# A change to a kernel

A Trainium2 kernel in raw Bass for eight cores. Each change is traced through the code before it is run; then its result is given, and at the end why.

## The inputs

From the reference program:

~~~python
D_MODEL = 2048
BATCH = 1
SEQ = 16384
DEPTH = 1
MIX_WIDTH = D_MODEL
A_HEAD_DIM = 128
A_WIDTH = MIX_WIDTH // 2
A_HEADS = A_WIDTH // A_HEAD_DIM
A_PATTERNS = ((128, 1), (512, 4), (2048, 16))
B_HEAD_DIM = 64
B_WIDTH = MIX_WIDTH - A_WIDTH
B_HEADS = B_WIDTH // B_HEAD_DIM
B_KV_HEADS = 2
B_GROUP = B_HEADS // B_KV_HEADS
B_KV_WIDTH = B_KV_HEADS * B_HEAD_DIM
B_WINDOW = 128
IN_WIDTH = 3 * A_WIDTH + B_WIDTH + 2 * B_KV_WIDTH
FF_MULTIPLE = 256
D_FF = ((8 * D_MODEL + 3 * FF_MULTIPLE - 1) // (3 * FF_MULTIPLE)) * FF_MULTIPLE
BLOCK = 128
ROPE_THETA = 10000.0
ALPHA = (2 * DEPTH) ** 0.25
BETA = (8 * DEPTH) ** -0.25
LN_EPS = 1e-5
RMS_EPS = 1e-6
kernel_name = "hymba_dilated_sinkswa_deepnorm_swiglu"
def setup_inputs(seed: int = 0) -> dict:
    key = jax.random.key(seed)
    ks = jax.random.split(key, 14)
    f32 = jnp.float32
    x = jax.random.normal(ks[0], (BATCH, SEQ, D_MODEL), f32)
    col_scale = jnp.asarray(np.concatenate([
        np.ones(2 * A_WIDTH, np.float32), np.full(A_WIDTH, BETA, np.float32),
        np.ones(B_WIDTH + B_KV_WIDTH, np.float32), np.full(B_KV_WIDTH, BETA, np.float32)]))
    w_in = jax.random.normal(ks[1], (DEPTH, D_MODEL, IN_WIDTH), f32) * (D_MODEL ** -0.5) * col_scale
    b_in = 0.02 * jax.random.normal(ks[2], (DEPTH, IN_WIDTH), f32)
    sinks = 0.5 * jax.random.normal(ks[3], (DEPTH, B_HEADS), f32)
    g_mix_a = 1.0 + 0.02 * jax.random.normal(ks[4], (DEPTH, A_WIDTH), f32)
    g_mix_b = 1.0 + 0.02 * jax.random.normal(ks[5], (DEPTH, B_WIDTH), f32)
    w_out = jax.random.normal(ks[6], (DEPTH, MIX_WIDTH, D_MODEL), f32) * (MIX_WIDTH ** -0.5) * BETA
    ln1_g = 1.0 + 0.02 * jax.random.normal(ks[7], (DEPTH, D_MODEL), f32)
    ln1_b = 0.02 * jax.random.normal(ks[8], (DEPTH, D_MODEL), f32)
    w_up = jax.random.normal(ks[9], (DEPTH, D_MODEL, 2 * D_FF), f32) * (D_MODEL ** -0.5) * BETA
    w_down = jax.random.normal(ks[10], (DEPTH, D_FF, D_MODEL), f32) * (D_FF ** -0.5) * BETA
    ln2_g = 1.0 + 0.02 * jax.random.normal(ks[11], (DEPTH, D_MODEL), f32)
    ln2_b = 0.02 * jax.random.normal(ks[12], (DEPTH, D_MODEL), f32)
    return {"x": x, "w_in": w_in, "b_in": b_in, "sinks": sinks, "g_mix_a": g_mix_a,
            "g_mix_b": g_mix_b, "w_out": w_out, "ln1_g": ln1_g, "ln1_b": ln1_b,
            "w_up": w_up, "w_down": w_down, "ln2_g": ln2_g, "ln2_b": ln2_b}
~~~

## The kernel

This version passes the check below. Parts that the changes do not touch are left out, as marked.

~~~python
import math
from contextlib import ExitStack
import numpy as np
import concourse.bass as bass
import concourse.mybir as mybir
from concourse.bass_utils import run_bass_kernel_spmd
F32 = mybir.dt.float32
BF16 = mybir.dt.bfloat16
AF = mybir.ActivationFunctionType
ALU = mybir.AluOpType
NCORES = 8
S = 16384
# ... lines 13 to 21 left out
TS = 512
NT = TOK // TS
ROW = 1024
HALO = 66
class Prog:
    def __init__(self, eng):
        self.eng = eng
        self.passed = {}
    def wait_ge(self, sem, value):
        if value > self.passed.get(sem, 0):
            self.passed[sem] = value
            self.eng.wait_ge(sem, value)
def projection_tiles():
    out = [("k0", i, tt) for tt in range(4) for i in range(8)]
    out += [("v0", g, m) for g in range(2) for m in range(16)]
    out += [("kh", 0, 0), ("vh", 0, 0)]
    out += [("kb", 0, tt) for tt in range(4)] + [("vb", 0, tt) for tt in range(4)]
    out += [("q", j, tt) for j in range(8) for tt in range(4)]
    out += [("v1", g, m) for g in range(2) for m in range(16)]
    out += [("k1", i, tt) for i in range(8) for tt in range(4)]
    return out
TILES = projection_tiles()
NO = {t: n for n, t in enumerate(TILES)}
TURNED = ("k0", "kh", "kb", "q", "k1")
VALUES = ("v0", "v1")
def running(kinds):
    out, c = [], 0
    for t in TILES:
        c += t[0] in kinds
        out.append(c)
    return out
# ... lines 53 to 58 stand in the diff
    if kind == "k0":
        return a, 1
    if kind in ("kh", "kb"):
        return 3, 2
    if kind in ("vh", "vb"):
        return 4, 2
    if kind == "q":
        return Q_SLOT[a]
    if kind == "k1":
        return K_SLOT[a]
    return (7 + a, 2 - a) if a < 2 else (a % 2, 5 + a // 2)
TOGETHER = (8, 9, 10, 11)
def bank_of(n):
    return 3 + n - 8 if n in TOGETHER else n % 2 if n < 168 else 1 - n % 2
def before_of(n):
    if n in TOGETHER:
        return -1
    return n - 6 if n in (12, 13) else n - 2 if n < 168 else 167
LEAD, STEPS_B = 25, 64
ATT_B = [0] * 104
for si_ in range(STEPS_B):
    ATT_B[LEAD + (si_ + 1) * (95 - LEAD) // STEPS_B - 1] += 1
FIRST_B = [sum(ATT_B[:k]) for k in range(105)]
def step_b(si):
    return si // 32, (si % 32) // 2, si % 2 == 0
SQ_B = [172 + j for j in range(8)]
SQ_A = [180 + j for j in range(8)]
SUM_A = [186 + j // 3 for j in range(8)]
# ... lines 87 to 97 left out
def build(debug=False):
# ... lines 99 to 125 left out
    with stack:
        ARENA_EL = 106400
        arena = stack.enter_context(nc.sbuf_tensor("arena", [128, ARENA_EL], BF16))
        PB = [stack.enter_context(nc.psum_tensor("pb%d" % i, [128, 512], F32)) for i in range(7)]
        PT = stack.enter_context(nc.psum_tensor("pt", [128, 1024], BF16))
        banks = [PB[i][:, :] for i in range(7)] + [PT[:, :].bitcast(F32)]
        def sem(name):
            return stack.enter_context(nc.semaphore(name))
        def sems(name, n):
            return [sem("%s%d" % (name, i)) for i in range(n)]
        def at(o, n, dty):
            nel = n * (2 if dty == F32 else 1)
            assert o + nel <= ARENA_EL, (o, nel)
            v = arena[:, o:o + nel]
            return v.bitcast(F32) if dty == F32 else v
        cur = {"o": 0}
        def take(n, dty):
            ap = at(cur["o"], n, dty)
            cur["o"] = (cur["o"] + n * (2 if dty == F32 else 1) + 15) // 16 * 16
            return ap
        def ring(n, dty, count):
            return [take(n, dty) for i in range(count)]
        cst = take(4 * 128, BF16)
        IDENT, PERMA, PERMB, ONES = (cst[:, i * 128:(i + 1) * 128] for i in range(4))
        binb = take(NCH_IN, F32)
        gmix = take(KC, F32)
        lnp = take(4 * KC, F32).rearrange("p (a b) -> p a b", a=4)
        lnp_flat = lnp.rearrange("p a b -> p (a b)")
        esink = take(8, F32)
        h_base = cur["o"]
        cur["o"] += 2560
# ... lines 157 to 162 stand in the diff
        ropeA = ring(1024, F32, 4)
        o_w = cur["o"]
        wsl = ring(KC * 128, BF16, 5)
        t1 = ring(512, F32, 2)
        t2 = take(512, F32)
        o_bva = cur["o"]
        bva = take(1024, F32)
        kbh = take(128, BF16)
        vbh = take(128, BF16)
        yro = ring(512, BF16, 4)
        o_h = cur["o"]
        xh = [[take(KC * 256, BF16) for i in range(2)] for t_ in range(4)]
        wsl += [at(o_rb + i * 2048, 2048, BF16) for i in range(4)]
        vw_rb = at(o_rb, KC * 512, BF16)
        vw_x3 = at(o_rb + 8192 + 3 * KC * 512, KC * 512, BF16)
        vw_w = at(o_w, KC * 512, BF16)
        spill_k = [at(o_rb + 8192 + 2 * KC * 512 + i * 512, 512, BF16) for i in range(16)]
        spill_v = [at(o_w + i * 512, 512, BF16) for i in range(12)]
        spill_o = [at(o_h + 4096 + i * 512, 512, BF16) for i in range(8)]
        halo_x = at(o_h, 4 * KC * 512, BF16).rearrange("p (t k c) -> p t k c", t=4, k=KC)
        cur["o"] = o_h
        kTB = take(TOK, BF16)
        vTB = take(TOK, BF16)
        cur["o"] += 4096
        q4 = []
        for g in range(2):
            q4.append(take(4 * TOK, BF16))
            cur["o"] += 640 if g == 0 else 0
# ... lines 191 to 201 left out
        k1 = [take(17 * 128, BF16), at(o_bva, 17 * 128, BF16)]
        maskA = at(o_w + 2 * KC * 128, 12 * 512, BF16)
        qa = [at(h_base + i * 512, 512, BF16) for i in range(2)]
        rs_first = [vblk[0][:, i * 1024:(i + 1) * 1024].bitcast(F32) for i in range(2)]
        psum = [[at(h_base + 1024 + (3 * i + j) * 512, 512, BF16) for j in range(3)] for i in range(2)]
        cur["o"] = h_base + FC * ROW
# ... lines 208 to 213 left out
        acc = [[at(o_r8 + (2 * h + i) * ROW, TS, F32) for i in range(2)] for h in range(2)]
# ... lines 215 to 221 left out
        rq = accb + [at(o_ab + 1024 + 10240 + i * TS, TS, BF16) for i in range(2)]
        sq4 = sq + zb
        tmp1 = at(o_ab, TS, F32)
        o_w2 = cur["o"]
        w2 = ring(FC * 128, BF16, 2) + [at(o_wk, FC * 128, BF16)]
        mc = [[at(o_w2 + FC * 128 + (2 * h + i) * ROW, TS, F32) for i in range(2)] for h in range(2)]
        o_x = cur["o"]
        zacc = at(o_x - 3072, TS, F32)
        zcast = [at(o_x - 2048 + i * TS, TS, BF16) for i in range(2)]
        xt = [ring(TS, BF16, KC) for t in range(2)]
        zr = ring(TS, F32, KC)
        zx = [at(o_x + i * ROW, TS, F32) for i in range(KC)]
        sq1 = take(TS, F32)
        za = zr + [at(h_base + i * ROW, TS, F32) for i in range(4)]
        hrow = [at(h_base + (f + 12) % FC * ROW, 2 * TS, BF16) for f in range(FC)]
        yt_o = (h_base + 4 * ROW, o_w2)
        yt = [[at(o + c * TS, TS, BF16) for c in range(KC)] for o in yt_o]
        wo = [at(h_base + (12 + 2 * n) * ROW, KC * 128, BF16) for n in range(KC)]
        wv = [at(h_base + (20 + 4 * i) * ROW, KC * 256, BF16) for i in range(2)]
        o_z = o_x + 2 * KC * TS
        a11, a12, a21, a22 = (at(o_x + i * 4096, 4096, BF16) for i in range(4))
        s1, s2, s5 = (at(o_z + i * ROW, 4096, BF16) for i in (12, 8, 4))
        s6, s7 = a21, a12
        u1, u6 = (at(o_sg + i * ROW, 1024, BF16) for i in range(2))
        u3, u4, u7 = (at(o_xr + i * ROW, 1024, BF16) for i in range(3))
        c22 = [at(o_r8 + i * ROW, TS, F32) for i in range(2)]
        m2s, c11 = (at(o_r8 + i * ROW, TS, F32) for i in (2, 3))
        g21 = xr[3]
        zrow = [at(h_base + i * ROW, TS, F32) for i in range(12)]
        w_in, xh_in, xo_in = sems("w_in", 9), [sems("xh_in%d_" % t, 2) for t in range(4)], sems("xo_in", 4)
        ropeA_in, ropeB_in = sems("ropeA_in", 4), sems("ropeB_in", 4)
        cst_in, binb_in, bva_in, small_in = sem("cst_in"), sem("binb_in"), sem("bva_in"), sem("small_in")
        vx3_in, vrb_in, vww_in = sem("vx3_in"), sem("vrb_in"), sem("vww_in")
        maskA_in, maskB_in = sem("maskA_in"), sem("maskB_in")
        k0_out, v0_out, o_out = sems("k0_out", 4), sems("v0_out", 3), sems("o_out", 2)
        ysB_out, yro_out = sems("ysB_out", 2), sems("yro_out", 4)
        kT_in, v_in = sems("kT_in", 2), sems("v_in", 2)
        y_in, wo_in, xr_in = sems("y_in", 4), sems("wo_in", 4), sems("xr_in", 4)
# ... lines 260 to 266 stand in the diff
        q_full, q_dve, k1_set = sem("q_full"), sem("q_dve"), sem("k1_set")
        sa_full, sa_exp, sa_mask, pv_full = sem("sa_full"), sem("sa_exp"), sem("sa_mask"), sem("pv_full")
        la_inv, ya_set = sem("la_inv"), sem("ya_set")
        qa_set, ps_set, l_full = sem("qa_set"), sem("ps_set"), sem("l_full")
        sqa_set, ss_full, rt_set, sc_set = (sem(n) for n in ("sqa_set", "ss_full", "rt_set", "sc_set"))
        o_full, z_set, st_set, st_full = (sem(n) for n in ("o_full", "z_set", "st_set", "st_full"))
        zs_set, zs_full = sem("zs_set"), sem("zs_full")
        fin_dve, fin_act, ln1_dve, x_set = (sem(n) for n in ("fin_dve", "fin_act", "ln1_dve", "x_set"))
        m_full, copy_set, comb_set, us_set = (sem(n) for n in ("m_full", "copy_set", "comb_set", "us_set"))
        xs_dve, xs_pool, gate_set, h_set = (sem(n) for n in ("xs_dve", "xs_pool", "gate_set", "h_set"))
        dn_full, r_set, zz_set, zsq_set, acc_set = (sem(n) for n in ("dn_full", "r_set", "zz_set", "zsq_set", "acc_set"))
        cast_set, tot_full, ln2_dve, ln2_act, ln2_pool, mc_set = (
            sem(n) for n in ("cast_set", "tot_full", "ln2_dve", "ln2_act", "ln2_pool", "mc_set"))
        pe, act, dve, pool, sp = Prog(nc.tensor), Prog(nc.scalar), Prog(nc.vector), Prog(nc.gpsimd), Prog(nc.sync)
        scale_a, scale_b = 1.0 / math.sqrt(128.0), 1.0 / math.sqrt(64.0)
        def x_cols(half, tt, kc, lo, hi):
            if half == 0:
                return xh[tt][kc // 8][:, (kc % 8) * 512 + lo:(kc % 8) * 512 + hi]
            return xo[tt][:, kc * 512 + lo:kc * 512 + hi]
        def by_block(t, tt):
            return t.rearrange("p (b c i) -> p c b i", b=16, c=4)[:, tt, :, :]
        def by4(t):
            return t.rearrange("p (m a) -> p a m", a=4)
        def like(ap, dst):
            return ap if len(dst.shape) == 2 else ap.rearrange("p (a b) -> p a b", a=dst.shape[1])
        def turned_to(n):
            kind, a, b = TILES[n]
            if kind == "k0":
                return spill_k[(8 * b + a) % 16]
            if kind == "k1":
                return spill_o[(4 * a + b) % 8]
            if kind == "kh":
                return kbh
            if kind == "kb":
# ... lines 301 to 303 left out
        sB = [banks[3], banks[4], banks[7]]
        sA, QA = [banks[3], banks[4], banks[7]], [banks[0], banks[2]]
        OA, LA = [banks[5], banks[1]], banks[6]
        def turn_bank(n):
            return banks[2] if n < 168 else banks[6]
        def segments(u):
            r, i = u // 6, u % 6
            h, k = r // 4, r % 4
            kt = kT[h % 2]
            own, halo, blk = kt[:, TOK:2 * TOK], kt[:, 0:TOK], k1[h % 2]
            p2 = lambda j: own[:, 512 * k + 128 * j:512 * k + 128 * j + 128] if j >= 0 else halo[:, 512 * k + 384:512 * k + 512]
            p3 = lambda t, a: by4(t[:, 512 * k:512 * k + 512])[:, a, :]
            p1 = lambda b: blk[:, 128 * (b + 1):128 * (b + 2)]
            if i == 0:
                return [(p2(-1), 33 + k, 0, 128, ("c", 0)), (p2(0), 17 + 4 * k, 128, 256, ("c", 0)),
                        (p2(1), 17 + 4 * k + 1, 384, 128, ("c", 128))]
            if i == 1:
                return [(p2(1), 17 + 4 * k + 1, 0, 128, ("c", 256)), (p2(2), 17 + 4 * k + 2, 128, 256, ("c", 256)),
                        (p2(3), 17 + 4 * k + 3, 384, 128, ("c", 384))]
            if i in (2, 3):
                v0 = (37 if i == 2 else 53) + 4 * k
                return [(p3(halo if i == 2 else own, a), v0 + a, 128 * a, 128, ("a", a)) for a in range(4)]
            b0 = 0 if i == 4 else 8
            segs = [(p1(b0 - 1), b0, 0, 32, ("c", 32 * b0))]
            segs += [(p1(b), b + 1, 32 + 64 * (b - b0), 64, ("c", 32 * b)) for b in range(b0, b0 + 7)]
            return segs + [(p1(b0 + 7), b0 + 8, 480, 32, ("c", 32 * (b0 + 7)))]
        def query_view(t, where, n):
            return by4(t)[:, where[1], :] if where[0] == "a" else t[:, where[1]:where[1] + n]
# ... lines 332 to 347 stand in the diff
            before = before_of(n)
            if n == 169:
                pe.wait_ge(q_dve, 3)
            elif before >= 0 and TILES[before][0] in VALUES:
# ... lines 352 to 358 stand in the diff
                    pe.wait_ge(vrb_in if a else vx3_in, 16)
                    w = vw_rb if a else vw_x3
                else:
                    pe.wait_ge(vrb_in if a else vww_in, 32 if a else 16)
                    pe.wait_ge(xo_in[tt], 16)
                    w = vw_rb if a else vw_w
                for kc in range(KC):
                    ins = nc.tensor.matmul(pb, x_cols(half, tt, kc, s0, s0 + 128), w[:, kc * 512:(kc + 1) * 512],
                                           start=(kc == 0), stop=(kc == KC - 1))
                ins.then_inc(acc_full, 1)
            else:
                s, load = slot_of(kind, a)
                w = wsl[s]
                pe.wait_ge(w_in[s], 16 * load)
                for kc in range(KC):
                    if kind in ("kh", "vh"):
                        o, x = pb[:, 0:128].rearrange("p (a b) -> p a b", a=4), halo_x[:, :, kc, 480:512]
# ... lines 376 to 384 stand in the diff
                        o, x = pb, x_cols(1, b, kc, 0, 512)
                    ins = nc.tensor.matmul(o, w[:, kc * 128:(kc + 1) * 128], x, start=(kc == 0), stop=(kc == KC - 1))
                ins.then_inc(acc_full, 1)
            if after_turn:
                pe_turn(n - 1)
        def pe_tiles_together():
            for half in range(2):
                pe.wait_ge(xh_in[1][half], 16)
                for n in TOGETHER:
                    kind, a, b = TILES[n]
                    s, load = slot_of(kind, a)
                    if half == 0:
                        pe.wait_ge(w_in[s], 16 * load)
                    for kc in range(8 * half, 8 * half + 8):
                        ins = nc.tensor.matmul(banks[bank_of(n)], wsl[s][:, kc * 128:(kc + 1) * 128],
# ... lines 400 to 409 stand in the diff
                if i:
                    pe.wait_ge(vt_copied, i)
                for j in range(min(8, 17 - 8 * i)):
                    b = 8 * i + j - 1
                    src = vbh if b < 0 else vTB[:, 128 * b:128 * b + 128]
                    ins = nc.tensor.transpose(PT[:, j * 128:(j + 1) * 128], src, IDENT)
                ins.then_inc(vt_full, 1)
        def pe_score_b(si):
            g, qb, prev = step_b(si)
            kb = qb - 1 if prev else qb
            qv = q4[g].rearrange("p (a w) -> p a w", w=512)
            pe.wait_ge(rope_dve, 3 * TURN_NO[NO["q", 4 * g + 3, 3]])
            pe.wait_ge(vt_copied, 3)
            for e in range(2):
                s = 2 * si + e
                lo, hi = 64 * e, 64 * e + 64
                kk = kbh[lo:hi, :] if kb < 0 else kTB[lo:hi, 128 * kb:128 * kb + 128]
                if s >= 3:
                    pe.wait_ge(sb_exp, s - 2)
                nc.tensor.matmul(sB[s % 3].rearrange("p (a w) -> p a w", w=32), kk, qv[lo:hi, :, 32 * qb:32 * qb + 32],
                                 start=True, stop=True).then_inc(sb_full, 1)
        def pe_value_b(si):
            g, qb, prev = step_b(si)
            kb = qb - 1 if prev else qb
            pe.wait_ge(sb_mask, 2 * si + 2)
            if prev and si >= 2:
                pe.wait_ge(lb_sum, si // 2)
                pe.wait_ge(yb_set, si // 2)
            for e in range(2):
                v0 = (kb + 1) * 128 + 64 * e
# ... lines 440 to 445 left out
        def pe_query(r, lo, hi):
            h, k = r // 4, r % 4
            s, load = slot_of("qa", h)
            if lo == 0:
                pe.wait_ge(w_in[s], 16 * load)
                if r == 0:
                    pe.wait_ge(acc_act, ACT_NO[166])
                elif r == 1:
                    pe.wait_ge(rope_dve, 3 * TURN_NO[167] - 1)
                else:
                    pe.wait_ge(q_dve, 4 * (r - 2) + 3)
                    if r == 2:
                        pe.wait_ge(acc_act, ACT_NO[169])
            for kc in range(lo, hi):
                ins = nc.tensor.matmul(QA[r % 2], wsl[s][:, kc * 128:(kc + 1) * 128], x_cols(1, k, kc, 0, 512),
                                       start=(kc == 0), stop=(kc == KC - 1))
# ... lines 462 to 482 left out
        def pe_value_a(u):
            r, i = u // 6, u % 6
            h = r // 4
            ob, p_ = OA[r % 2], pba[i]
# ... lines 487 to 490 left out
            elif i == 0 and r == 1:
                pe.wait_ge(acc_act, ACT_NO[169])
# ... lines 493 to 496 left out
            for j, (keys, vi, o, n, where) in enumerate(segs):
                ins = nc.tensor.matmul(query_view(ob, where, n), v_[:, vi * 128:(vi + 1) * 128], p_[:, o:o + n],
                                       start=(i == 0 and j == 0), stop=(i == 5 and j == len(segs) - 1), skip_group_check=True)
            ins.then_inc(pv_full, 1)
        def pe_sums_a(r):
# ... lines 502 to 504 left out
            else:
                pe.wait_ge(rope_dve, 3 * TURN_NO[169])
# ... lines 507 to 560 left out
        def pe_out_part(t, n, lo, hi, begins, ends):
# ... lines 562 to 572 left out
            for kc in range(lo, hi):
                ins = nc.tensor.matmul(out_bank(k), wo[n][:, kc * 128:(kc + 1) * 128], yt[t % 2][kc],
                                       start=(begins and kc == lo), stop=(ends and kc == hi - 1))
            if ends:
                ins.then_inc(o_full, 1)
        def pe_up(g, j):
# ... lines 579 to 616 left out
            for kc in range(8):
                ins = nc.tensor.matmul(pb, w[:, kc * 128:(kc + 1) * 128], x[:, kc * TS:(kc + 1) * TS],
                                       start=(j < 4 and kc == 0), stop=(j > 2 and kc == 7), skip_group_check=True)
# ... lines 620 to 645 left out
        def pe_program():
            for n in range(HALO):
                if n == TOGETHER[0]:
                    pe_tiles_together()
                elif n not in TOGETHER:
# ... lines 651 to 662 left out
            pe_turn(167)
            pe_tile(168)
            pe_tile(169)
            pe_turn(169)
# ... lines 667 to 706 left out
                            if t + 1 < NT and SQ_STEP[g][j] == n - 1:
                                pe_square_sum(t + 1, 8 * (1 - g) + j)
            for f in range(FC):
                for j in range(7):
                    pe_up(f, j)
                    if f == 0 and j == 0:
                        pe_stats(62)
                        pe_stats(63)
            for i in range(32):
                pe_down(0, i, i // 2, i % 2, 0, FC)
            for f in range(FC):
                for j in range(7):
                    pe_up(FC + f, j)
                    if f < 2 and j == 0:
                        pe_totals(f)
            for i, (n, h) in enumerate(TAIL):
                if i == 29:
                    pe_down(1, i, n, h, 0, 24)
                    pe_totals(2)
                    pe_down(1, i, n, h, 24, FC)
                else:
                    pe_down(1, i, n, h, 0, FC)
            pe_totals(3)
        def act_evict(n):
            kind, a, b = TILES[n]
            ch = {"k0": 8 + a, "k1": 8 + a, "q": 16 + a, "kh": 24, "kb": 24, "vh": 25, "vb": 25}[kind]
            w = 128 if kind in ("kh", "vh") else 512
            src = banks[bank_of(n)][:, 0:w]
# ... lines 735 to 749 stand in the diff
                act.wait_ge(sb_full, s + 1)
                if si >= 2:
                    act.wait_ge(ob_full, si - 1)
                nc.scalar.activation(out=pb4[s % 4], in_=sB[s % 3], func=AF.Exp, scale=scale_b).then_inc(sb_exp, 1)
        def act_inverse_b(b):
            l_ = lsb4[b % 2]
            act.wait_ge(lb_sum, b + 1)
            nc.scalar.activation(out=l_, in_=l_, func=AF.Ln).then_inc(lb_inv, 1)
            act.wait_ge(lb_inv, 2 * b + 1)
            nc.scalar.activation(out=l_, in_=l_, func=AF.Exp, scale=-1.0).then_inc(lb_inv, 1)
        def act_exp_a(u):
            r, i = u // 6, u % 6
            act.wait_ge(sa_full, u + 1)
            if u < 6:
                act.wait_ge(ob_full, 64)
                act.wait_ge(yb_set, 32)
            else:
                act.wait_ge(pv_full, u - 5)
                act.wait_ge(ps_set, 3 * (r - 1) + i // 2 + 1)
            nc.scalar.activation(out=pba[i], in_=sA[u % 3], func=AF.Exp, scale=scale_a).then_inc(sa_exp, 1)
        def act_query_a(r):
            act.wait_ge(q_dve, 4 * r + 4)
            if r >= 2:
                act.wait_ge(sa_full, 6 * (r - 2) + 4)
            nc.scalar.copy(out=qa[r % 2].rearrange("p (a m) -> p a m", a=4), in_=by4(qr[r % 3])).then_inc(qa_set, 1)
        def act_inverse_a(r):
            l_ = lsb[r % 2]
            act.wait_ge(l_full, r + 1)
# ... lines 778 to 782 left out
        def act_square(t, j):
            c = CH_ORDER[j]
            if t == 0:
                dst = kT[0][:, 512 * (j % 8):512 * (j % 8) + 512]
# ... lines 787 to 793 left out
            else:
                dst = rq[j % 4]
# ... lines 796 to 800 left out
            nc.scalar.activation(out=dst, in_=yt[t % 2][c], func=AF.Square).then_inc(sqa_set, 1)
# ... lines 802 to 844 left out
        def act_up_copy(g, i):
            src, dst = ((banks[0], c22[g % 2]), (banks[1], m2s), (banks[2], c11))[i]
# ... lines 847 to 858 left out
            nc.scalar.copy(out=dst, in_=src).then_inc(copy_set, 1)
# ... lines 860 to 932 left out
        def act_program():
# ... lines 934 to 937 left out
            act_evict(NO["kh", 0, 0])
            act_evict(NO["vh", 0, 0])
            for k in range(104):
                if TILES[HALO + k][0] not in VALUES:
# ... lines 942 to 1004 left out
                    act_finish(4 + f, sq1)
                act_up_copy(FC + f, 1)
                act_up_copy(FC + f, 2)
                act_silu(FC + f, 0)
                act_silu(FC + f, 1)
                if 1 <= f <= 32:
                    act_ln2(f - 1)
            for i, (n, h) in enumerate(TAIL):
                if i < 29:
                    act_residual(32 + i)
                if i == 29:
                    for j in range(29, 32):
                        act_residual(32 + j)
                    act_finish(6, tmp1)
                act_sum_squares(1, 32 + i, n, h)
                if i == 29:
                    act_tail_copies(0)
                    for m in range(6):
                        act_tail(0, m)
                if i == 30:
                    for m in range(6, 13):
                        act_tail(0, m)
            for m in range(13, 16):
                act_tail(0, m)
            act_finish(7, tmp1)
            act_tail_copies(1)
            for m in range(16):
                act_tail(1, m)
        def dve_turn(n):
# ... lines 1034 to 1040 stand in the diff
            elif kind in ("kb", "q"):
                tab = ropeB[b]
                dve.wait_ge(ropeB_in[b], 16)
            else:
                tab = ropeA[b]
                dve.wait_ge(ropeA_in[b], 16 if kind == "k0" else 32)
            if n >= 168:
# ... lines 1048 to 1054 stand in the diff
                c = 8 * b + a
                dve.wait_ge(k0_out[c // 4 % 4], 64 * (c // 16))
            elif kind == "k1":
                c = 32 + 4 * a + b
                dve.wait_ge(o_out[c // 4 % 2], 64 * (c // 8))
            dst = turned_to(n)
            dve.wait_ge(rope_dve, 3 * r + 2)
            nc.vector.tensor_tensor(out=dst, in0=like(a_, dst), in1=like(b_, dst), op=ALU.add).then_inc(rope_dve, 1)
        def dve_value(n):
            kind, g, m = TILES[n]
            c = 16 * g + m
            if kind == "v0":
                dst = spill_v[c % 12]
                dve.wait_ge(v0_out[c // 4 % 3], 64 * (c // 12))
            else:
                dst = spill_o[c % 8]
                dve.wait_ge(o_out[c // 4 % 2], 64 * (c // 8))
            dve.wait_ge(bva_in, 16)
            dve.wait_ge(acc_full, n + 1)
            nc.vector.tensor_tensor(out=dst, in0=banks[bank_of(n)], in1=bva[:, g * 512:(g + 1) * 512],
                                    op=ALU.add).then_inc(acc_val, 1)
        def dve_mask_b(si):
            g, qb, prev = step_b(si)
            mi = (2 if qb == 0 else 1) if prev else 0
            dve.wait_ge(maskB_in, 16)
            for e in range(2):
                s = 2 * si + e
                dve.wait_ge(sb_exp, s + 1)
# ... lines 1083 to 1097 left out
        def dve_query(r, part):
            h, k = r // 4, r % 4
            cs, sn = ropeA[k][:, 0:512], ropeA[k][:, 512:1024]
            a_, b_, qb_ = t1[r % 2], t2, QA[r % 2]
            bias = binb[:, h:h + 1]
            if part == 0:
# ... lines 1104 to 1107 left out
                dve.wait_ge(rope_dve, 3 * TURN_NO[169 if r else 167])
                nc.vector.scalar_tensor_tensor(out=a_, in0=qb_, scalar=bias, in1=cs, op0=ALU.add,
                                               op1=ALU.mult).then_inc(q_dve, 1)
                nc.vector.scalar_tensor_tensor(out=b_[0:64, :], in0=qb_[64:128, :], scalar=bias[64:128], in1=sn[64:128, :],
                                               op0=ALU.add, op1=ALU.mult).then_inc(q_dve, 1)
            elif part == 1:
                nc.vector.scalar_tensor_tensor(out=b_[64:128, :], in0=qb_[0:64, :], scalar=bias[0:64], in1=sn[0:64, :],
                                               op0=ALU.add, op1=ALU.mult).then_inc(q_dve, 1)
            else:
# ... lines 1117 to 1121 left out
                nc.vector.tensor_tensor(out=qr[r % 3], in0=a_, in1=b_, op=ALU.subtract).then_inc(q_dve, 1)
        def dve_turn_k(h, c):
# ... lines 1124 to 1129 left out
            if c == 0:
                nc.vector.tensor_copy(out=k1[h % 2][:, 0:128].rearrange("p (c i) -> p c i", c=4),
                                      in_=src[:, 0:TOK].rearrange("p (c w) -> p c w", c=4)[:, :, 480:512]).then_inc(k1_set, 1)
            nc.vector.tensor_copy(out=k1[h % 2][:, 128:].rearrange("p (b c i) -> p c b i", b=16, c=4)[:, c, :, :],
# ... lines 1134 to 1220 left out
        def dve_weights(g, i):
            b11, b12, b21, b22 = (up_block(g, b) for b in range(4))
            dst, x, y, op, product = ((u1, b11, b22, ALU.add, 1), (u6, b11, b12, ALU.add, 4), (u7, b21, b22, ALU.add, 5),
# ... lines 1224 to 1240 left out
            nc.vector.tensor_tensor(out=dst, in0=x, in1=y, op=op).then_inc(us_set, 1)
# ... lines 1242 to 1244 left out
        def dve_x_sum(p, i, q):
            dst, x, y, op = (v if e == 3 else v[:, q * 1024:(q + 1) * 1024] for e, v in enumerate(x_sum(i)))
# ... lines 1247 to 1254 left out
            nc.vector.tensor_tensor(out=dst, in0=x, in1=y, op=op).then_inc(xs_dve, 1)
# ... lines 1256 to 1277 left out
            p, h = c // 2, c % 2
            i = [30, 31, 28, 31][c]
            dve.wait_ge(acc_set, acc_no(32 * p + i))
            if c:
                dve.wait_ge(tot_full, c)
            else:
                dve.wait_ge(ss_full, 64)
            if c == 3:
                dve.wait_ge(fin_dve, 14)
            for j in range(2):
                nc.vector.tensor_copy(out=accb[j], in_=acc[h][j]).then_inc(cast_set, 1)
        def dve_ln2(m):
            h, n = m // 16, m % 16
            mu, vr = stat_banks(h)
            z = wk[m % 4]
            dve.wait_ge(fin_act, 3 * (4 + h) + 3)
            dve.wait_ge(wk_in[m % 4], 16 * (8 + m // 4 + 1))
            nc.vector.tensor_tensor(out=z, in0=z, in1=mu, op=ALU.subtract).then_inc(ln2_dve, 1)
            dve.wait_ge(ln2_dve, 2 * m + 1)
            nc.vector.tensor_tensor(out=z, in0=z, in1=vr, op=ALU.mult).then_inc(ln2_dve, 1)
        def dve_tail(h, n):
            if n % 3 == 2:
                return
            mu, vr = stat_banks(h)
            z, k = zz_of(1, n, h), 64 + 2 * (11 * h + n - n // 3)
            dve.wait_ge(mc_set, 2 * h + 2)
            nc.vector.tensor_tensor(out=z, in0=z, in1=mu, op=ALU.subtract).then_inc(ln2_dve, 1)
            dve.wait_ge(ln2_dve, k + 1)
# ... lines 1306 to 1312 stand in the diff
                    nc.vector.tensor_scalar(out=gmix, in0=gmix, scalar1=32.0, scalar2=None, op0=ALU.mult).then_inc(gmix_set, 1)
                if TILES[n][0] in VALUES:
# ... lines 1315 to 1321 stand in the diff
                if k == 11:
                    for i in range(3):
                        w = min(8, 17 - 8 * i) * 128
                        dve.wait_ge(vt_full, i + 1)
                        nc.vector.tensor_copy(out=vnat[:, i * 1024:i * 1024 + w], in_=PT[:, 0:w]).then_inc(vt_copied, 1)
                for si in range(FIRST_B[k], FIRST_B[k + 1]):
                    if si and si % 2 == 0:
                        dve_sums_b(si // 2 - 1)
                    dve_mask_b(si)
                    if si and si % 2 == 0:
                        dve_finish_b(si // 2 - 1)
                if FIRST_B[k + 1] == STEPS_B and ATT_B[k]:
                    dve_sums_b(31)
                    dve_finish_b(31)
            dve_turn(167)
            for part in range(3):
                dve_query(0, part)
            for c in range(4):
                dve_turn_k(0, c)
            dve_turn(168)
            dve_turn(169)
            for u in range(200):
                r, i = u // 6, u % 6
                h, k = r // 4, r % 4
                if u < 192:
                    dve_mask_a(u)
                    if k >= 2 and i in (0, 2) and h + 1 < 8:
                        dve_turn_k(h + 1, 2 * (k - 2) + i // 2)
# ... lines 1350 to 1424 left out
                    dve_finish(6, tmp1)
                dve_down(32 + i, i, n, h)
                if i == 28:
                    dve_cast(2)
                if i == 29:
                    for m in range(6):
                        dve_tail(0, m)
                if i == 30:
                    for m in range(6, 13):
                        dve_tail(0, m)
            dve_cast(3)
            for m in range(13, 16):
                dve_tail(0, m)
            dve_finish(7, tmp1)
            for m in range(16):
                dve_tail(1, m)
        def pool_w(ch, s):
            nc.gpsimd.dma_start(out=wsl[s], in_=win_d[ch]).then_inc(w_in[s], 16)
        def pool_y(t, lo, hi):
            dst = at(yt_o[t % 2] + lo * TS, (hi - lo) * TS, BF16).rearrange("p (c w) -> p c w", w=TS)
            nc.gpsimd.dma_start(out=dst, in_=ys_d[lo:hi, :, t * TS:(t + 1) * TS].rearrange("c p w -> p c w")).then_inc(y_in[2 * (t % 2) + (lo == 0)], 16)
        def pool_xh(tt, i):
            nc.gpsimd.dma_start(out=xh[tt][i], in_=xT_d[0, tt, :, i * KC * 256:(i + 1) * KC * 256]).then_inc(xh_in[tt][i], 16)
        def pool_rope_a(half, tt):
            nc.gpsimd.dma_start(out=ropeA[tt], in_=ropeA_d[half, tt]).then_inc(ropeA_in[tt], 16)
        def pool_xo(tt):
            nc.gpsimd.dma_start(out=xo[tt], in_=xT_d[1, tt]).then_inc(xo_in[tt], 16)
        def pool_sums_a(r, j):
# ... lines 1453 to 1459 stand in the diff
            if j == 1:
                pair, dst = two.rearrange("p (t a m) -> p t a m", t=2, a=4), by4(dst)
            else:
                w = 128 if j == 0 else 32
                pair, dst = two.rearrange("p (n t w) -> p t n w", t=2, w=w), dst.rearrange("p (n w) -> p n w", w=w)
            nc.gpsimd.tensor_tensor(out=dst, in0=pair[:, 0, :, :], in1=pair[:, 1, :, :], op=ALU.add).then_inc(ps_set, 1)
        WK_ALL = [16 * c for c in (22, 22, 21, 21)]
        def pool_x_sum(i, q):
            dst, x, y, op = x_sum(i)
            v = slice(q * 1024, (q + 1) * 1024)
            pool.wait_ge(x_set, 32)
            pool.wait_ge(ln1_dve, 64 if i == 0 else 72)
            if i == 2:
                pool.wait_ge(xs_pool, 4)
            nc.gpsimd.tensor_tensor(out=dst[:, v], in0=x[:, v], in1=y[:, v], op=op).then_inc(xs_pool, 1)
        def pool_z_sum(t, n):
            k = 16 * t + n
            pool.wait_ge(z_set, k + 1)
            if n == 1:
                pool.wait_ge(zs_set, 16 * t)
            else:
                pool.wait_ge(zs_set, k - 1)
            if n == 15 and t >= 2:
                pool.wait_ge(zs_full, t - 1)
            first = z_of(t, 0) if n == 1 else zacc
            nc.gpsimd.tensor_tensor(out=zcast[t % 2] if n == 15 else zacc, in0=first, in1=z_of(t, n),
                                    op=ALU.add).then_inc(zs_set, 2 if n == 15 else 1)
        def pool_program():
# ... lines 1488 to 1503 left out
            pool.wait_ge(acc_full, NO["k0", 7, 3] + 1)
# ... lines 1505 to 1510 left out
            for tt in range(4):
                pool.wait_ge(rope_dve, 3 * TURN_NO[NO["k0", 7, tt]])
# ... lines 1513 to 1524 left out
            pool.wait_ge(acc_full, NO["kb", 0, 3] + 1)
# ... lines 1526 to 1536 left out
            pool.wait_ge(rope_dve, 3 * TURN_NO[NO["q", 7, 3]])
# ... lines 1538 to 1542 left out
            pool.wait_ge(acc_full, NO["k1", 0, 3] + 1)
            pool_w(13, 4)
            pool.wait_ge(acc_full, NO["k1", 1, 3] + 1)
# ... lines 1546 to 1548 left out
            pool.wait_ge(acc_full, NO["k1", 2, 3] + 1)
            pool_w(15, 1)
            pool.wait_ge(acc_full, NO["k1", 5, 3] + 1)
# ... lines 1552 to 1554 left out
            for r in range(32):
                pool_sums_a(r, 0)
                pool_sums_a(r, 1)
                if r == 0:
                    for h in (2, 3):
                        pool.wait_ge(acc_full, NO["k1", h + 4, 3] + 1)
# ... lines 1561 to 1683 left out
        def sp_store_keys(n):
            kind, i, tt = TILES[n]
            half = int(kind == "k1")
            c = 32 + 4 * i + tt if half else 8 * tt + i
            c0 = half * TOK + tt * 512
            sp.wait_ge(rope_dve, 3 * TURN_NO[n])
            nc.sync.dma_start(out=kvs_d[i, :, c0:c0 + 512],
                              in_=turned_to(n)).then_inc(o_out[c // 4 % 2] if half else k0_out[c // 4 % 4], 16)
        def sp_store_values(n):
            kind, g, m = TILES[n]
# ... lines 1694 to 1699 left out
        def sp_program():
# ... lines 1701 to 1711 left out
            for k in range(102):
# ... lines 1713 to 1720 left out
                if TILES[n - 1][0] == "k1":
                    sp_store_keys(n - 1)
                if TILES[n][0] == "v1":
# ... lines 1724 to 1806 left out
def _masks(core):
# ... lines 1808 to 1818 left out
    for k in range(4):
        qn = 4 * np.arange(32)[None, :] + k
        c1, p1 = z(kn <= qn), z(kn >= qn)
        first.append(cat(off(p1), c1, *([p1, c1] * 7)))
        second.append(cat(*([p1, c1] * 8)))
# ... lines 1824 to 1835 left out
def prepare_inputs(x, w_in, b_in, sinks, g_mix_a, g_mix_b, w_out, ln1_g, ln1_b, w_up, w_down, ln2_g, ln2_b):
# ... lines 1837 to 1871 left out
    for c in range(NCORES):
# ... lines 1873 to 1885 left out
        in_maps.append(m)
    return in_maps
_NC_CACHE = {}
def kernel(**inputs):
# ... lines 1890 to 1895 left out
    for c in range(NCORES):
# ... lines 1897 to 1899 left out
        outs.append(o)
    out = np.concatenate(outs, 0)[None].astype(np.float32)
    return np.ascontiguousarray(out)
~~~

## The check

Each version is built for the chip and then run in the instruction-level simulator with its race detector on. The run must end, and the outputs must be finite and agree with the reference within bounds. A version can fail by a data race, a semaphore race, a deadlock, NaN or inf, wrong values, a read of memory that it has not written, or a refusal by the build. The simulator fills memory that was never written with NaN and refuses most reads of bytes that still belong to an earlier tile.

## Change 1, to the kernel above

~~~diff
--- before.py
+++ after.py
@@ -53,6 +53,28 @@
 TURN_NO = running(TURNED)
 ACT_NO = running(TURNED + ("vh", "vb"))
 VAL_NO = running(VALUES)
+def by_matrix(n):
+    kind = TILES[n][0]
+    return kind in ("kh", "kb", "q") or kind == "k1" and n >= 166
+def by_dma(n):
+    return TILES[n][0] in ("k0", "k1") and n < 166
+MATRIX_NO, SWAP_NO, MATRIX_BEFORE, PRE_OF, PRE_BEFORE = [], [], [], [], []
+last_matrix_, users_, swaps_, matrices_ = -1, {}, 0, 0
+for n_ in range(len(TILES)):
+    MATRIX_BEFORE.append(last_matrix_)
+    buf_ = -1
+    if by_dma(n_):
+        buf_ = swaps_ % 3
+        swaps_ += 1
+    elif by_matrix(n_):
+        buf_ = matrices_ % 2
+        matrices_ += 1
+        last_matrix_ = n_
+    SWAP_NO.append(swaps_)
+    MATRIX_NO.append(matrices_)
+    PRE_OF.append(buf_)
+    PRE_BEFORE.append(users_.get(buf_, -1))
+    users_[buf_] = n_
 Q_SLOT = [(0, 2), (1, 2), (2, 2), (3, 3), (4, 3), (0, 3), (1, 3), (4, 4)]
 K_SLOT = [(4, 5), (0, 4), (1, 4), (2, 3), (3, 4), (4, 6), (0, 5), (1, 5)]
 def slot_of(kind, a):
@@ -157,6 +179,8 @@
         pre = ring(512, BF16, 2)
         ropeBh = take(256, F32)
         assert cur["o"] == h_base + 4096
+        pre.append(at(h_base, 512, BF16))
+        swapped = [at(h_base + 512 + i * 512, 512, BF16) for i in range(3)]
         o_rb = cur["o"]
         ropeB = ring(1024, F32, 4)
         xo = ring(KC * 512, BF16, 4)
@@ -260,7 +284,7 @@
         wk_out, wk_in, zd_out = sems("wk_out", 6), sems("wk_in", 4), sems("zd_out", 4)
         w2_in, wv_in, out_out = sems("w2_in", 3), sems("wv_in", 2), sem("out_out")
         acc_full, acc_act, acc_val = sem("acc_full"), sem("acc_act"), sem("acc_val")
-        rot_full, rope_dve = sem("rot_full"), sem("rope_dve")
+        rot_full, rope_dve, swap_in = sem("rot_full"), sem("rope_dve"), sems("swap_in", 3)
         vt_full, vt_copied, gmix_set, esink_set = sem("vt_full"), sem("vt_copied"), sem("gmix_set"), sem("esink_set")
         sb_full, sb_exp, sb_mask = sem("sb_full"), sem("sb_exp"), sem("sb_mask")
         ob_full, lb_sum, lb_inv, yb_set = sem("ob_full"), sem("lb_sum"), sem("lb_inv"), sem("yb_set")
@@ -332,16 +356,15 @@
         def y0_of(r):
             return yt[0][r // 4] if r % 4 == 0 else yro[(r - r // 4 - 1) % 4]
         def pe_turn(n):
-            r = TURN_NO[n] - 1
             w = 128 if TILES[n][0] == "kh" else 512
             perm = PERMA if TILES[n][0] in ("k0", "k1") else PERMB
             pe.wait_ge(cst_in, 16)
             pe.wait_ge(acc_act, ACT_NO[n])
-            if r >= 1:
-                pe.wait_ge(rope_dve, 3 * r - 1)
+            if MATRIX_BEFORE[n] >= 0:
+                pe.wait_ge(rope_dve, 3 * TURN_NO[MATRIX_BEFORE[n]] - 1)
             if n == 168:
                 pe.wait_ge(lb_sum, 32)
-            nc.tensor.matmul(turn_bank(n)[:, 0:w], perm, pre[r % 2][:, 0:w], start=True, stop=True).then_inc(rot_full, 1)
+            nc.tensor.matmul(turn_bank(n)[:, 0:w], perm, pre[PRE_OF[n]][:, 0:w], start=True, stop=True).then_inc(rot_full, 1)
         def pe_tile(n):
             kind, a, b = TILES[n]
             pb = banks[bank_of(n)]
@@ -352,7 +375,7 @@
                 pe.wait_ge(acc_val, VAL_NO[before])
             elif before >= 0:
                 pe.wait_ge(acc_act, ACT_NO[before])
-            after_turn = n > 0 and n != 168 and TILES[n - 1][0] in TURNED
+            after_turn = n > 0 and n != 168 and by_matrix(n - 1)
             if kind in VALUES:
                 half, tt, s0 = int(kind == "v1"), b // 4, (b % 4) * 128
                 if kind == "v0":
@@ -376,9 +399,6 @@
                     elif kind == "k0":
                         if kc % 8 == 0:
                             pe.wait_ge(xh_in[b][kc // 8], 16)
-                        if kc == 8 and a == 0 and after_turn:
-                            pe_turn(n - 1)
-                            after_turn = False
                         o, x = pb, x_cols(0, b, kc, 0, 512)
                     else:
                         pe.wait_ge(xo_in[b], 16)
@@ -400,10 +420,6 @@
                                                x_cols(0, b, kc, 0, 512), start=(kc == 0), stop=(kc == KC - 1))
                     if half == 1:
                         ins.then_inc(acc_full, 1)
-                        if n > TOGETHER[0]:
-                            pe_turn(n - 1)
-                    elif n == TOGETHER[0]:
-                        pe_turn(n - 1)
         def pe_turn_v():
             pe.wait_ge(acc_act, ACT_NO[NO["vb", 0, 3]])
             for i in range(3):
@@ -735,15 +751,20 @@
             act.wait_ge(binb_in, 16)
             act.wait_ge(acc_full, n + 1)
             if kind in TURNED:
-                r = TURN_NO[n] - 1
-                dst = pre[r % 2][:, 0:w]
-                if r >= 2:
-                    act.wait_ge(rot_full, r - 1)
-                    act.wait_ge(rope_dve, 3 * (r - 2) + 1)
+                dst = pre[PRE_OF[n]][:, 0:w]
+                if PRE_BEFORE[n] >= 0:
+                    act.wait_ge(rope_dve, 3 * TURN_NO[PRE_BEFORE[n]] - 1)
             else:
                 dst = vbh if kind == "vh" else by_block(vTB, b)
             nc.scalar.activation(out=dst, in_=like(src, dst), func=AF.Identity, bias=binb[:, ch:ch + 1],
                                  scale=1.0).then_inc(acc_act, 1)
+            if by_dma(n):
+                d = SWAP_NO[n] - 1
+                act.wait_ge(acc_act, ACT_NO[n])
+                if d >= 3:
+                    act.wait_ge(swap_in[d % 3], 32 * (d // 3))
+                nc.scalar.dma_start(out=swapped[d % 3][0:64, :], in_=dst[64:128, :]).then_inc(swap_in[d % 3], 16)
+                nc.scalar.dma_start(out=swapped[d % 3][64:128, :], in_=dst[0:64, :]).then_inc(swap_in[d % 3], 16)
         def act_exp_b(si):
             for e in range(2):
                 s = 2 * si + e
@@ -1034,7 +1055,8 @@
             kind, a, b = TILES[n]
             r = TURN_NO[n] - 1
             w = 128 if kind == "kh" else 512
-            a_, b_, p_, q_ = t1[r % 2][:, 0:w], t2[:, 0:w], pre[r % 2][:, 0:w], turn_bank(n)[:, 0:w]
+            a_, b_, p_ = t1[r % 2][:, 0:w], t2[:, 0:w], pre[PRE_OF[n]][:, 0:w]
+            q_ = swapped[PRE_OF[n]] if by_dma(n) else turn_bank(n)[:, 0:w]
             if kind == "kh":
                 tab = ropeBh
                 dve.wait_ge(small_in, 64)
@@ -1048,7 +1070,10 @@
                 dve.wait_ge(q_dve, 4)
             dve.wait_ge(acc_act, ACT_NO[n])
             nc.vector.tensor_tensor(out=a_, in0=p_, in1=tab[:, 0:w], op=ALU.mult).then_inc(rope_dve, 1)
-            dve.wait_ge(rot_full, r + 1)
+            if by_dma(n):
+                dve.wait_ge(swap_in[PRE_OF[n]], 32 * ((SWAP_NO[n] - 1) // 3 + 1))
+            else:
+                dve.wait_ge(rot_full, MATRIX_NO[n])
             dve.wait_ge(rope_dve, 3 * r)
             nc.vector.tensor_tensor(out=b_, in0=q_, in1=tab[:, w:2 * w], op=ALU.mult).then_inc(rope_dve, 1)
             if kind == "k0":
@@ -1306,7 +1331,9 @@
             nc.vector.tensor_tensor(out=z, in0=z, in1=vr, op=ALU.mult).then_inc(ln2_dve, 1)
         def dve_program():
             for n in range(HALO):
-                if n and TILES[n - 1][0] in TURNED:
+                if n >= 2 and by_dma(n - 2):
+                    dve_turn(n - 2)
+                if n and by_matrix(n - 1):
                     dve_turn(n - 1)
                 if n == 48:
                     dve.wait_ge(small_in, 64)
@@ -1315,7 +1342,9 @@
                     dve_value(n)
             for k in range(102):
                 n = HALO + k
-                if TILES[n - 1][0] in TURNED:
+                if by_dma(n - 2):
+                    dve_turn(n - 2)
+                if by_matrix(n - 1):
                     dve_turn(n - 1)
                 if TILES[n][0] in VALUES:
                     dve_value(n)
@@ -1453,7 +1482,7 @@
             pool.wait_ge(sa_mask, 6 * r + 2 * j + 2)
             if r == 1 and j == 0:
                 pool.wait_ge(rope_dve, 3 * TURN_NO[169])
-                pool.wait_ge(rot_full, TURN_NO[169])
+                pool.wait_ge(rot_full, MATRIX_NO[169])
             elif r >= 2:
                 pool.wait_ge(l_full, r - 1)
             dst, two = psum[r % 2][(0, 2, 1)[j]], p6[:, 1024 * j:1024 * j + 1024]
~~~

### Trace

1. Hunks in order.
 - Tables: `by_matrix`, `by_dma`, `MATRIX_NO`, `SWAP_NO`, `MATRIX_BEFORE`, `PRE_OF`, `PRE_BEFORE`.
 - Memory: `pre[2]` at `h_base`, three `swapped` buffers at `h_base+512`, +1024, +1536.
 - Semaphores: `swap_in`, three.
 - `pe_turn`: operand `pre[PRE_OF[n]]`, wait from `MATRIX_BEFORE`.
 - `pe_tile`, `pe_tiles_together`: turns of DMA tiles removed.
 - `act_evict`: new buffer wait, two DMAs on the ACT queue.
 - `dve_turn`: reads `swapped` or PSUM; waits `swap_in` or `rot_full`.
 - `dve_program`: DMA tiles are turned two tiles later, matrix tiles one later.
 - Pool: `rot_full` wait now `MATRIX_NO[169]`.

2. Tile numbers: k0 0–31, v0 32–63, kh 64, vh 65, kb 66–69, vb 70–73, q 74–105, v1 106–137, k1 138–169. DMA tiles are 0–31 (d 0–31) and 138–165 (d 32–59). Matrix tiles are 64, 66–69, 74–105, 166–169: 1+4+32+4 = 41.

3. Is DVE order still TURN_NO order, as `dve.wait_ge(rope_dve, 3 * r)` requires? Trip 33 turns 31; trip 65 turns 64. Trip 106 turns 105; trip 140 turns 138. Trip 167 runs `dve_turn(165)`, then `dve_turn(166)`. After the loop come 167, 168, 169. No tile is skipped or repeated, and the counts rise in order.

4. Does each matrix tile get one `pe_turn`? Tile 64 gets it inside `pe_tile(65)`, 69 in tile 70, 105 in tile 106, 166 in tile 167. `pe_turn(167)` and `pe_turn(169)` are explicit; 168 comes through `after_turn` of 169. Tile 168 is excluded by `n != 168`. So `rot_full` reaches 41 and both the DVE waits and the Pool wait can be met. No printed wait retains the old count.

5. Is bank 2 safe in `pe_turn`? For 166, `MATRIX_BEFORE` is 105, and `3*TURN_NO[105]-1` means the second DVE op, which read the bank, is complete. Tile 64 has no predecessor, and k0 no longer writes the bank. `pe_query` r=1 still waits `3*TURN_NO[167]-1`. The removed turns also took away PE waits on `acc_act`: banks 3–6 of tiles 8–11 are covered later, since tile 14 waits `ACT_NO[12]`. `cst_in` is still waited by `pe_turn(64)`.

6. Is `pre` overwritten too early? `PRE_BEFORE` waits `3*TURN_NO-1`, the completion of the b multiply. That multiply followed the a multiply and `swap_in` or `rot_full`, so DVE, DMA and PE readers are done.
 - d=3 (tile 3): buffer 0, previous tile 0, wait 2.
 - Tile 64: buffer 0, previous 30. Tile 66: buffer 1, previous 31.
 - Tile 138: d=32, buffer 2, previous 29. Tile 139: buffer 0, previous 105. Tile 140: buffer 1, previous 104.
 - Tile 166: matrix index 37, buffer 1, previous 164. Tile 167: buffer 0, previous 163. Tiles 168, 169: previous 166, 167.
 Each is the true last user.

7. Is `swapped[d%3]` rewritten while DVE reads it? Its last reader is d−3, or an earlier turn than `PRE_BEFORE` names where matrix tiles lie between. DVE waits `3*r` in each turn, so a later `rope_dve` count includes earlier turns. The same wait closes this too.

8. Can `swap_in` be met by the wrong increments? Two DMAs add 16 each and share the semaphore. The Trainium skill's DMA page warns that two DMAs in flight on one semaphore make intermediate values meaningless. DVE waits `32 * (d // 3 + 1)`, the full sum of both, and ACT waits `32*(d//3)` before the next pair: d=3 waits 32, d=59 waits 608 and DVE 640. No later pair is in flight. The DMA source is ordered by `act.wait_ge(acc_act, ACT_NO[n])`, since queue order on ACT would not prove completion.

9. Memory overlay. `h_base` reserves 2560, then `pre` takes 1024 and `ropeBh` 512, which the assert confirms at 4096. `pre[2]` occupies 0–511, `swapped` 512–2047. Printed later owners are `qa` (0–1023) and `psum[0]` (1024–2559). `qa[0]` is written after `q_dve` 4, and `dve_query(0)` waits `3*TURN_NO[167]`, beyond tile 165. Its DMAs were awaited by DVE through `swap_in`. `psum[0]` waits `sa_mask` 2, from DVE masks still later in its program. `psum[1]` over `pre[0]`, `pre[1]` waits `3*TURN_NO[169]`. Lines 191–201 could hold another owner, but the reservation equals `qa` plus `psum[0]` exactly.

10. Is a plain half swap what `PERMA` did? `dve_query` uses the same `ropeA`: row d<64 gives a − q[d+64]·sn[d+64], row d≥64 gives a − q[d−64]·sn[d−64]. Rotary embedding therefore needs sn negative in the lower half and positive in the upper. In `dve_turn` the result is a + b with b = swap·sn on the same row, which is right only if the permutation carries no sign. The two DMAs give precisely that, and bf16 data is moved unchanged. All 128 partitions and 512 columns are written before the read; both SBUF inputs start at partition 0.

11. Deadlock with the later turn? `act_evict(n)` needs turn n−3, at the head of DVE trip n−1, whose own needs are tile n−3's eviction and DMAs. For 166, turn 164 is at trip 166; attention B steps end at k=94, so nothing blocks there. q tiles from 76 on need turn n−2's second op, whose `rot_full` comes in `pe_tile(n-1)`, ahead of tile n. Turns 8–11 need only evictions, and tiles 12, 13 wait evictions 6, 7.

12. Turn 31 now follows `dve_value(32)`, while Pool waits `3*TURN_NO[31]`. Tile 32 needs `vx3_in`; that buffer lies in `xo[3]`, outside the rings of k0. Where its load is issued is left out (1488–1510 or 1513–1524); the printed lines show no cycle. Spill reuse: tile 146 (c=40) waits for stores of 138–141, whose turns come at trips 140–143, before 148. SP just waits longer.

13. Weighing: no printed fault. The riskiest access is the ACT-queue DMA into `swapped` and its DVE read; `dve.wait_ge(swap_in[PRE_OF[n]], ...)` closes the read and the `PRE_BEFORE` wait closes the rewrite. Residual risk lies in unseen loads and overlays. The forecast is a pass.

Verdict before the run: it passes the check (chance of passing: 86 in 100).

### Result

The version passed the check.

## Why change 1 passed

A near version deadlocked:

~~~text
DeadlockException: Deadlock detected!
simulate(): machine quiescent with 5 timeline(s) still parked — deadlock:
  Core 0: DVE waits for PE, PE waits for DVE.
  Core 0: DVE is stuck at I-21626 (EventSemaphore, just before kernel.py:1078): rot_full (Sem192) is 1 and must be >= 2. PE I-1219 (Matmult, kernel.py:367) would add 1, but comes 1 instruction after I-1218, where PE is stuck; 39 more instructions would add to it.
  Core 0: PE is stuck at I-1218 (EventSemaphore, just before kernel.py:367): rope_dve (Sem193) is 97 and must be >= 98. DVE I-21628 (TensorTensor, kernel.py:1078) would add 1, but comes 2 instructions after I-21626, where DVE is stuck; 202 more instructions would add to it.
[cut]
~~~

From that version to this one:

~~~diff
--- before.py
+++ after.py
@@ -1334,4 +1334,6 @@
                 if n >= 2 and by_dma(n - 2):
                     dve_turn(n - 2)
+                if n and by_matrix(n - 1):
+                    dve_turn(n - 1)
                 if n == 48:
                     dve.wait_ge(small_in, 64)
~~~

The split could most easily have broken at tile 64 (`kh`), the only matrix tile turned in the first DVE loop. `HALO` is 66, so that loop runs n = 0 to 65 and turns tile 64 at n = 65. The line that keeps it right is `if n and by_matrix(n - 1): dve_turn(n - 1)`.

The near version has no such line there, so turn 64 never runs on DVE. Its message fits exactly. The 32 `k0` turns give `rope_dve` 96, and the first op of turn 66 makes 97. That turn then needs `rot_full` at `MATRIX_NO[66]` = 2, while only the rotation of tile 64 has counted. PE stands in front of the rotation of tile 66, at `3 * TURN_NO[MATRIX_BEFORE[66]] - 1` = 3·33 − 1 = 98. Each needs the other's next increment. The counts agree as well: 41 rotations less two leave 39, and 300 DVE increments less 97 and the next one leave 202.

The deciding rule comes from the code: waits and tables count every turn in `TILES`, so each must be issued once, in order. In the passing version turn 64 brings `rope_dve` to 99, and PE passes its wait for 98.

On a chip. No chip run of this version is shown, and a pass in the simulator leaves that open.

The trace in hindsight. Step 3 decided it: "Trip 65 turns 64", with no turn skipped or repeated; step 4 added the 41 rotations. The buffer predecessors, the `swap_in` totals (608 and 640 for d = 59) and the tile numbers of the deadlock check recount correctly. Step 11 is too narrow in "whose own needs are tile n−3's eviction and DMAs" and "need only evictions": `dve_turn` also waits for its rope table (`ropeA_in`) and, before its add, for earlier stores (`k0_out`, `o_out`), and turns 8–11 need their own swap DMAs.

Step 9 is false in "Printed later owners are `qa` (0–1023) and `psum[0]` (1024–2559)": `za`, `zrow` and `hrow` are also printed at `h_base`, for later stages.

Step 10 infers the signs of `PERMA` and of the tables, which are left out; steps 9 and 12 also touch left-out lines. The pass settles, for the simulator, the doubts about overlays, signs and the load before tile 32.

To carry over. When one kind of work is split into two paths with different delays, list for every loop which items each path issues, and check that each item counted in the wait tables is issued exactly once and in order, including a lone item near a loop's end.
